# A change to a kernel

A Trainium2 kernel in raw Bass. Each change is traced through the code before it is run; then its result is given, and at the end why.

## The inputs

From the reference program:

~~~python
D_MODEL = 1024
BATCH = 1
SEQ = 512
DEPTH = 2
PLE_DIM = 256
MLA_HEADS = 8
MLA_NOPE = 64
MLA_ROPE = 32
MLA_V = 64
MLA_QK = MLA_NOPE + MLA_ROPE
MLA_Q_LORA = 384
MLA_KV_LORA = 128
ROPE_THETA = 10000.0
Q_BLOCK = 128
FNET_GROUPS = 4
GQA_Q_HEADS = 8
GQA_KV_HEADS = 2
GQA_GROUP = GQA_Q_HEADS // GQA_KV_HEADS
GQA_HEAD_DIM = 64
WINDOW = 128
WIN_BLOCK = 128
FFN_DIM = -(-8 * D_MODEL // (3 * 256)) * 256
RMS_EPS = 1e-6
IN_SPLITS = (MLA_Q_LORA, MLA_KV_LORA, MLA_ROPE,
             GQA_Q_HEADS * GQA_HEAD_DIM, GQA_KV_HEADS * GQA_HEAD_DIM, GQA_KV_HEADS * GQA_HEAD_DIM,
             D_MODEL, D_MODEL, D_MODEL)
IN_COLS = sum(IN_SPLITS)
DEPTH_2 = 1
CHUNK = 64
N_MEM = 256
BRANCH_WIDTH = 512
N_BRANCH = 3
LRU_WIDTH = BRANCH_WIDTH
LRU_BLOCKS = 8
LRU_BLOCK = LRU_WIDTH // LRU_BLOCKS
CONV_WIDTH = 4
LRU_C = 8.0
POOL_WIDTH = BRANCH_WIDTH
POOL_WINDOWS = (2, 4, 8, 16)
POOL_GROUPS = len(POOL_WINDOWS)
POOL_GROUP = POOL_WIDTH // POOL_GROUPS
ATT_HEADS = 8
def setup_inputs(seed=0):
    out = dict(first_inputs(seed))
    for name, value in second_inputs(seed + 1).items():
        if name != "x":
            out[name + "_2"] = value
    return out
def setup_inputs(seed=0):
    import zlib
    import numpy as np
    out = dict(_drawn_inputs(seed))
    spreads = {}
    factors = {'mla_q_norm': 3.863,
     'gqa_sink': 5.128,
     'g_mix_pre_2': 5.053,
     'lru_b_a_2': 8.0,
     'lru_b_x_2': 8.0,
     'pool_scale_2': 8.0,
     'b_gate_2': 8.0,
     'g_mix_post_2': 7.368,
     'g_mem_pre_2': 8.0,
     'g_mem_kv_2': 5.414,
     'g_mem_post_2': 28.584,
     'g_ffn_pre_2': 21.753,
     'g_ffn_post_2': 37.976}
    for name, (base, spread) in spreads.items():
        noise = np.random.default_rng([zlib.crc32(name.encode()), seed]).standard_normal(out[name].shape)
        drawn = base * np.exp(spread * noise) if base else spread * noise
        out[name] = __import__('jax').numpy.asarray(drawn.astype(out[name].dtype))
    for name, factor in factors.items():
        out[name] = (out[name] * factor).astype(out[name].dtype)
    return out
~~~

## The kernel

This version passes the check below. Parts that the changes do not touch are left out, as marked.

~~~python
from contextlib import ExitStack
import numpy as np
import concourse.bass as bass
from concourse import mybir
F32 = mybir.dt.float32
F32R = mybir.dt.float32r
I32 = mybir.dt.int32
ALU = mybir.AluOpType
ACT = mybir.ActivationFunctionType
AX_X = mybir.AxisListType.X
P = 128
S = 512
# ... lines 13 to 36 left out
BLK = 16
UC = BLK * P
# ... lines 39 to 50 left out
        at = m * (first + second)
# ... lines 52 to 60 left out
TILES = {
# ... lines 62 to 80 left out
def end_units(tiles):
    return [max(t) // BLK for t in tiles]
def beside(name, t, per):
    n = max(max(tile) for tile in TILES[name]) + 1
    return range(min(per * t, n), min(per * t + per, n))
HALF = S // 2
def cols(half):
    return slice(half * HALF, half * HALF + HALF)
# ... lines 89 to 94 left out
def releases(name):
# ... lines 96 to 101 left out
    tiles = TILES[name]
    units = max(max(t) for t in tiles) // BLK + 1
    out, parts = [], 0
    for u in range(units):
        if name == "dn":
            n, done = 2 * (u // 3) + 1, u % 3 == 2
        else:
            n = max(i for i, t in enumerate(tiles) if any(b // BLK == u for b in t))
            done = max(tiles[n]) // BLK == u
# ... lines 111 to 114 left out
def stage(name, A=0, **more):
    c = dict(more)
    if name in TILES or name in ("four1", "four2"):
# ... lines 118 to 120 left out
        c["T"] = {"four1": 16, "four2": 5, "z1b": 4, "ple": KD + NO_TILES}.get(name) or len(TILES[name])
# ... lines 122 to 147 left out
    at, out = dict.fromkeys(KINDS, 0), {}
# ... lines 149 to 175 left out
class Counts:
    def __init__(self, base, layer):
        self.base, self.layer = base, layer
    def at(self, kind, stage_name, n):
        return self.layer * TOTAL1[kind] + (self.base[stage_name][kind] + n)
    def raw(self, u):
        return (self.layer * (TOTAL1["U"] // 2) + (u // 2 + 1)) * 16
def block_kernel(nc, stream, xT, pT, memT, vec1, cst, pos, out):
    with ExitStack() as ctx:
# ... lines 185 to 188 left out
        raw = [sb(f"raw{i}", 8 * i, [UC]) for i in range(2)]
        w_hi = [sb(f"w_hi{i}", 16 + 8 * i, [UC], F32R) for i in range(2)]
        w_lo = [sb(f"w_lo{i}", 32 + 8 * i, [UC], F32R) for i in range(2)]
# ... lines 192 to 311 left out
        hi_ready = sem("hi_ready")
        lo_ready = sem("lo_ready")
# ... lines 314 to 414 left out
        def _(sp):
            for p in range(2):
                sp.dma_start(raw[p][:, :], stream[p]).then_inc(raw_ready[p], 16)
            for p in range(2):
                k = slice(p * KD // 2, (p + 1) * KD // 2)
                sp.dma_start(x[:, k, :], xT.rearrange("(k p) s -> p k s", p=P)[:, k, :]).then_inc(x_loaded[p], 16)
            with sp.Fori(1, UNITS_PADDED // 2) as i:
                for p in range(2):
                    sp.wait_ge(lo_ready, i * 2 + (p - 1))
                    sp.dma_start(raw[p][:, :], stream[bass.ds(i * 2 + p, 1)].rearrange("a p n -> (a p) n")).then_inc(raw_ready[p], 16)
# ... lines 425 to 427 left out
        def _(pe):
            def mac(ps, w, bb, ncol, xh, xl, start, stop, swap=False):
                return mac_at(ps, w_hi[w][:, bb * P:bb * P + ncol], w_lo[w][:, bb * P:bb * P + ncol], xh, xl, start, stop, swap)
# ... lines 431 to 438 left out
            def free_bank(c, st, n):
                t = c.base[st]["T"] + n
                if t >= 4 or c.base is BASE2:
                    pe.wait_ge(tile_free, c.at("T", st, n - 3))
                return bank[t % 4]
            def run(c, st, operand, first=0, last=None, width=S, after=None, together=False):
                tiles = TILES[st]
                u0 = c.base[st]["U"]
                ends = {}
                for n, t in enumerate(tiles):
                    for j, b in enumerate(t):
                        ends[b // BLK] = (n, j)
                seen = -1 if first == 0 else tiles[first - 1][-1] // BLK
                if together:
                    pe.wait_ge(lo_ready, c.at("U", st, 1))
                    seen, first = 0, 2
                    two = [free_bank(c, st, n)[:, 0:width] for n in range(2)]
                    for j in range(KD):
                        for n in range(2):
                            xh, xl, need = operand(n, j)
                            if need is not None:
# ... lines 460 to 463 left out
                    if after is not None:
                        after(1)
                for n in range(first, len(tiles) if last is None else last):
                    t = tiles[n]
                    ps = free_bank(c, st, n)[:, 0:width]
                    for j, b in enumerate(t):
                        u = b // BLK
                        if u > seen:
                            pe.wait_ge(lo_ready, c.at("U", st, u + 1))
                            seen = u
                        xh, xl, need = operand(n, j)
                        if need is not None:
                            pe.wait_ge(need[0], need[1])
                        mm = mac(ps, (u0 + u) % 2, b % BLK, P, xh, xl, j == 0, j == len(t) - 1)
# ... lines 478 to 481 left out
                    if after is not None:
                        after(n)
            def run_blocks(c, st, operand, blocks, width=S):
                for b in blocks:
                    u = b // BLK
                    n = [i for i, t in enumerate(TILES[st]) if b in t][0]
                    t = TILES[st][n]
# ... lines 489 to 491 left out
                    if b % BLK == 0:
                        pe.wait_ge(lo_ready, c.at("U", st, u + 1))
                    xh, xl, need = operand(n, j)
                    if need is not None:
                        pe.wait_ge(need[0], need[1])
                    mm = mac(bank[(c.base[st]["T"] + n) % 4][:, 0:width], (c.base[st]["U"] + u) % 2, b % BLK, P, xh, xl,
# ... lines 498 to 500 left out
                    elif b % BLK == BLK - 1:
                        mm.then_inc(part_done, 1)
            def down(c, a_need):
                st = "dn"
                u0 = c.base[st]["U"]
                for u in range(12):
                    pair, part = u // 3, u % 3
                    pe.wait_ge(lo_ready, c.at("U", st, u + 1))
# ... lines 509 to 522 left out
            def square_sum(ready, value, src, start, stop, ps=None):
                pe.wait_ge(ready, value)
                ps = SS_BANK if ps is None else ps
# ... lines 526 to 540 left out
            def attention(c, st, ready, also=None):
                a = ATT[st]
                items = items_of(a)
                for sem_, value in ready:
                    pe.wait_ge(sem_, value)
                def scores(t):
                    h, b = items[t]
# ... lines 548 to 550 left out
                for t in range(len(items) + LAG):
                    if t < len(items) and a["biased"]:
# ... lines 553 to 557 left out
                    elif t < len(items):
# ... lines 559 to 561 left out
                    if t >= LAG:
                        i = t - LAG
                        h, b = items[i]
# ... lines 565 to 578 left out
                    if also is not None:
                        also(t)
                if a["per_tile"] == 2:
                    values_of_pair(c, st, len(items) // 2 - 1)
                else:
                    values(c, st, a["heads"] - 1)
            def values_of_pair(c, st, q):
# ... lines 586 to 590 left out
                ks, at = a["keys"](b), slice(b * P, b * P + P)
# ... lines 592 to 604 left out
            def merge_operand(which, st, need=None):
                def operand(n, j):
# ... lines 607 to 609 left out
                    return xh, xl, need(j) if need is not None and n == 1 else None
# ... lines 611 to 613 left out
            def project(c, st, hi, lo, need):
                run(c, st, lambda n, j: (hi(j, slice(0, S)), lo(j, slice(0, S)), need(j) if n == 0 else None), last=4)
                u0, seen = c.base[st]["U"], TILES[st][3][-1] // BLK
                for half in range(2):
                    for two in range(2):
                        ps = free_bank(c, st, 4 + 2 * half + two)
                        for i in range(2):
                            t = TILES[st][4 + 2 * two + i]
                            for j, b in enumerate(t):
                                if b // BLK > seen:
                                    seen = b // BLK
                                    pe.wait_ge(lo_ready, c.at("U", st, seen + 1))
                                mm = mac(ps[:, cols(i)], (u0 + b // BLK) % 2, b % BLK, P, hi(j, cols(half)), lo(j, cols(half)),
# ... lines 627 to 630 left out
            def first_units(c, st, norm_st, before):
                u0 = c.base[st]["U"]
                for half in range(2):
                    at = cols(half)
                    for p in range(2):
                        if half == 0:
                            pe.wait_ge(lo_ready, c.at("U", st, p + 1))
# ... lines 638 to 649 left out
            def gate_up(c, before):
# ... lines 651 to 653 left out
                with pe.Fori(1, KF // 2) as i:
                    for p in range(2):
                        pe.wait_ge(lo_ready, c.at("U", st, p + 1) + i * 2)
# ... lines 657 to 662 left out
            def first_block(L):
                c = Counts(BASE1, L)
                norm(c, "norm1", 1)
                pe.wait_ge(lo_ready, c.at("U", "four1", 1))
# ... lines 667 to 678 left out
                def even_sum(ps, uh, ul, stop):
                    for t in range(ST):
                        w, n = u2 % 2, S if t == 0 else EPAD
                        wh, wl = w_hi[w][:, COS_AT[t]:COS_AT[t] + n], w_lo[w][:, COS_AT[t]:COS_AT[t] + EPAD]
# ... lines 683 to 690 left out
                def sines(g):
                    ps = bank[(c.base["four2"]["T"] + 1 + g) % 4][:, ODD:S]
                    w = (u2 + 1) % 2
                    for t in range(ST):
                        at = slice(ODD * t, ODD * t + ODD)
                        mm = mac_at(ps, w_hi[w][:, at], w_lo[w][:, at], U_hi[:, g, t, GH:GW], U_lo[:, g, t, GH:GW], False, t == ST - 1, swap=True)
                    return mm
                pe.wait_ge(lo_ready, c.at("U", "four2", 1))
# ... lines 699 to 705 left out
                pe.wait_ge(lo_ready, c.at("U", "four2", 2))
                for g in range(GROUPS):
                    sines(g).then_inc(tile_done, 1)
                for m in range(KD):
                    pe.wait_ge(lo_ready, c.at("U", "bm", m + 1))
# ... lines 711 to 716 left out
                    at = slice(m * P, m * P + P)
# ... lines 718 to 741 left out
                attention(c, "mla", [(tile_free, c.at("T", "uq", 16)), (kr_copied, c.layer + 1)],
                          lambda t: run_blocks(c, "z1b", normed, beside("z1b", t, 2)))
# ... lines 744 to 749 left out
                attention(c, "gqa", [(tile_free, c.at("T", "z1b", 4))], lambda t: run_blocks(c, "am", am, beside("am", t, 3)))
# ... lines 751 to 765 left out
            def after_z2(n):
# ... lines 767 to 771 left out
                for t in idx_items(n):
# ... lines 773 to 777 left out
                    r = slice(64 * (hh % 2), 64 * (hh % 2) + 64)
# ... lines 779 to 794 left out
            def mem_kv(t):
                run_blocks(c, "mk", mem_operand, beside("mk", t, 2), N_MEM)
                if 16 <= t < 32:
                    half, rows, j = (t - 16) // 8, (t - 16) % 8 // 4, t % 4
                    u = c.base["mv"]["U"] + half
                    if t % 8 == 0:
                        pe.wait_ge(lo_ready, c.at("U", "mv", half + 1))
# ... lines 802 to 826 left out
        def result_value(c, st, m):
            return c.layer * RR1["all"] + ((RR1 if c.base is BASE1 else RR2)[st] + m + 1)
        SPLIT_AT = {"dn": 1}
        SPLIT_LATER = {name: max(end_units(TILES[name])) for name in ("dn", "ple")}
        def unit_steps(st, evac, split, n_units=None):
# ... lines 832 to 837 left out
            else:
                ends = end_units(TILES[st])
# ... lines 840 to 846 left out
        def _(act):
            chain = {"n": 0, "base": 0}
            def link(ins):
                chain["n"] += 1
                ins.then_inc(achain, 1)
                act.wait_ge(achain, chain["base"] + chain["n"])
            def split_unit(c, st, u, extra=None):
                v = c.base[st]["U"] + u + 2
                if c.base is BASE2 and v >= TOTAL2["U"]:
                    return
                kind, n = releases(st)[u]
                act.wait_ge(tile_done if kind == "T" else part_done, c.at(kind, st, n))
                if c.base is BASE1 and 0 <= v - c.base["bm"]["U"] < KD:
                    act.wait_ge(halves_ready, c.layer * KD + (v - c.base["bm"]["U"] + 1))
                else:
                    act.wait_ge(raw_ready[v % 2], c.raw(v))
                if st == "four1":
                    nc.scalar.activation(w_hi[v % 2][:, 0:UC // 2], raw[v % 2][:, 0:UC // 2], ACT.Copy)
                    nc.scalar.activation(wm_hi[:, :], raw[v % 2][:, UC // 2:UC], ACT.Copy).then_inc(hi_ready, 1)
                else:
                    nc.scalar.activation(w_hi[v % 2][:, :], raw[v % 2][:, :], ACT.Copy).then_inc(hi_ready, 1)
            def stage_loop(c, st, evac):
                unit_steps(st, evac, lambda u: split_unit(c, st, u))
            def take_hi(c, st, n, a, dst, func=ACT.Copy, src=None, **kw):
                act.wait_ge(tile_done, c.at("T", st, n + 1))
                t = c.base[st]["T"] + n
                ps = bank[t % 4] if src is None else src(bank[t % 4])
                nc.scalar.activation(dst, ps[:, :] if src is None else ps, func, **kw).then_inc(act_took, 1)
# ... lines 875 to 892 left out
            def root(ss_stage, c, ss, width, features, slot=0, ps=None, dst=None):
                act.wait_ge(ss_done, c.at("SS", ss_stage, ss))
                ps = SS_BANK if ps is None else ps
                r = rstd[:, slot, 0:width] if dst is None else dst
# ... lines 897 to 899 left out
                if ss_stage in SPLIT_LATER:
                    split_unit(c, ss_stage, SPLIT_LATER[ss_stage])
# ... lines 902 to 904 left out
            def norm(c, st, which, ready, then=None):
# ... lines 906 to 908 left out
                if then is not None:
# ... lines 910 to 931 left out
            def project_norm(c, st, after, which, norm_st):
                units = len(HALVED[st])
                log_table()
                for n in range(4):
                    squares_of_psum(c, st, n)
                    if n == 3 or n == 1 and units == 4:
                        split_unit(c, st, n // 2 if units == 4 else 0)
# ... lines 939 to 941 left out
                for m in range(KD):
                    raw_half(c, norm_st, which, after, 0, m)
                    if m == 2:
                        half_squares(c, st, 6)
                        if units == 4:
                            split_unit(c, st, 2)
                half_squares(c, st, 7)
                half_root(c, st, 1, 6, HALF_RSTD[1][:, 0:HALF])
                split_unit(c, st, units - 1)
# ... lines 951 to 955 left out
            def merge(c, which, st, b_gate=None, extra=None):
                def evac(n):
                    m = n // 2
                    if n % 2 == 0:
                        act.wait_ge(tile_free, c.at("T", st, n - 2))
                        kw = {} if b_gate is None else {"bias": cc("b_gate", 8 * b_gate + m)}
# ... lines 962 to 971 left out
                    if n % 2 == 1 and extra is not None:
                        extra(m)
                stage_loop(c, st, evac)
            def attention(c, st, sink=False, also=None):
                a = ATT[st]
                items = items_of(a)
                def set_sink(t):
                    nc.scalar.activation(a["prob"][t % 4][:, 0:1], vv("sink", items[t][0]), ACT.Copy,
# ... lines 980 to 982 left out
                for t in range(len(items) + LAG):
                    if t >= LAG:
                        i = t - LAG
                        h, b = items[i]
# ... lines 987 to 995 left out
                    if t < len(items):
                        h, b = items[t]
# ... lines 998 to 1005 left out
                        if sink and t + 4 < len(items):
                            act.wait_ge(exp_done, c.at("I", st, t + 1))
                            set_sink(t + 4)
                    if t >= LAG:
                        h, b = items[t - LAG]
# ... lines 1011 to 1014 left out
                    if also is not None and t >= 1:
                        also(t - 1)
                output_hi(c, st, a["heads"] // a["per_tile"] - 1)
            def after_blocks(c, st, blocks, evac):
                for b in blocks:
                    for n, t in enumerate(TILES[st]):
                        if t[-1] == b:
                            evac(n)
                    if b % BLK == BLK - 1 or b == TILES[st][-1][-1]:
                        split_unit(c, st, b // BLK)
# ... lines 1025 to 1028 left out
            def gate_up(c):
# ... lines 1030 to 1032 left out
                split_unit(c, st, 0)
# ... lines 1034 to 1036 left out
                split_unit(c, st, 1)
# ... lines 1038 to 1040 left out
                with act.Fori(1, KF // 2) as i:
                    for p in range(2):
# ... lines 1043 to 1048 left out
                        act.wait_ge(raw_ready[v], c.raw(u0 + p + 2) + i * 16)
                        nc.scalar.activation(w_hi[v][:, :], raw[v][:, :], ACT.Copy).then_inc(hi_ready, 1)
# ... lines 1051 to 1057 left out
            for v in range(2):
                act.wait_ge(raw_ready[v], 16)
                nc.scalar.activation(w_hi[v][:, :], raw[v][:, :], ACT.Copy).then_inc(hi_ready, 1)
            def first_block(L):
# ... lines 1062 to 1119 left out
                attention(c, "mla", also=lambda t: after_blocks(c, "z1b", beside("z1b", t, 2), evac_z1b))
# ... lines 1121 to 1124 left out
                attention(c, "gqa", sink=True, also=lambda t: after_blocks(c, "am", beside("am", t, 3), gate_am))
# ... lines 1126 to 1136 left out
                split_unit(c, "pp", 0)
# ... lines 1138 to 1222 left out
            def evac_mem(t):
                after_blocks(c, "mk", beside("mk", t, 2), lambda n: take_hi(c, "mk", n, n, mk[:, n, :], src=lambda ps: ps[:, 0:N_MEM]))
# ... lines 1225 to 1227 left out
                if t in (23, 31):
                    split_unit(c, "mv", (t - 23) // 8)
            attention(c, "dsa", also=evac_mem)
            merge(c, 2, "cm", 2)
            project_norm(c, "wout", "post1", 2, "normh")
            for u in range(2):
                split_unit(c, "mq", u)
# ... lines 1235 to 1247 left out
        def _(dve):
            chain = {"n": 0, "base": 0}
            def link(ins):
                chain["n"] += 1
                ins.then_inc(vchain, 1)
                dve.wait_ge(vchain, chain["base"] + chain["n"])
            def split_unit(c, st, u):
                v = c.base[st]["U"] + u + 2
                if c.base is BASE2 and v >= TOTAL2["U"]:
                    return
                dve.wait_ge(hi_ready, c.at("U", st, u + 3))
                if st == "four1":
                    half = slice(0, UC // 2)
                    nc.vector.tensor_tensor(w_lo[v % 2][:, half], raw[v % 2][:, half], w_hi[v % 2][:, half].bitcast(F32), ALU.subtract)
                    nc.vector.tensor_tensor(wm_lo[:, :], raw[v % 2][:, UC // 2:UC], wm_hi[:, :].bitcast(F32), ALU.subtract).then_inc(lo_ready, 1)
                else:
                    low_part(v % 2)
                if c.base is BASE1 and 0 <= v + 1 - c.base["bm"]["U"] < KD:
                    fold_weights(c, v + 1)
            def fold_weights(c, v):
                one, other = raw[v % 2][:, UC // 2:3 * UC // 4], raw[v % 2][:, 3 * UC // 4:UC]
                dve.wait_ge(raw_ready[v % 2], c.raw(v))
                link(nc.vector.tensor_tensor(other, one, other, ALU.subtract))
                nc.vector.scalar_tensor_tensor(out=one, in0=one, scalar=2.0, in1=other, op0=ALU.mult, op1=ALU.subtract).then_inc(halves_ready, 1)
            def low_part(s):
                nc.vector.tensor_tensor(w_lo[s][:, :], raw[s][:, :], w_hi[s][:, :].bitcast(F32), ALU.subtract).then_inc(lo_ready, 1)
            def stage_loop(c, st, evac):
                unit_steps(st, evac, lambda u: split_unit(c, st, u))
            def ps_of(c, st, n):
                return bank[(c.base[st]["T"] + n) % 4]
            def take_lo(c, st, n, a, dst, hi, width=S):
                dve.wait_ge(act_took, c.at("A", st, a + 1))
                nc.vector.tensor_tensor(dst, ps_of(c, st, n)[:, 0:width], hi.bitcast(F32), ALU.subtract).then_inc(tile_free, 1)
# ... lines 1281 to 1289 left out
            def result_slot(c, st, m):
                r = c.base[st]["R"] + m
                if r >= 4 or c.base is BASE2:
# ... lines 1293 to 1302 left out
            def post(c, before, st, which, gain, src, also=None, lo=None, lo_now=KD):
                g = vv if which == 1 else cc
                dve.wait_ge(rms_ready, c.at("N", st, 1))
                for m in range(KD + 2):
# ... lines 1307 to 1311 left out
                    if m == SPLIT_AT[before]:
                        split_unit(c, before, SPLIT_LATER[before])
                    if also is not None:
                        also(m)
                    if lo is not None and 0 <= m - 2 < lo_now:
                        lo(m - 2)
                if lo is not None:
                    for m in range(lo_now, KD):
                        lo(m)
            def post_shared(c, before, st, which, gain, src):
                g = vv if which == 1 else cc
                dve.wait_ge(rms_ready, c.at("N", st, 1))
                for m in range(KD):
# ... lines 1325 to 1329 left out
                    ins = nc.vector.scalar_tensor_tensor(out=sg[:, m % 2, :], in0=src[:, m, :], scalar=g(gain, m),
                                                         in1=POST_RSTD[:, :], op0=ALU.mult, op1=ALU.mult)
                    if m % 2 == 0:
                        ins.then_inc(post_ready, 1)
                    else:
                        link(ins)
                        nc.vector.tensor_tensor(x[:, m, :], x[:, m, :], sg[:, m % 2, :], ALU.add).then_inc(x_summed, 1)
                split_unit(c, before, SPLIT_LATER[before])
            def raw_lo(c, st, which, half, m):
                g = (vv if which == 1 else cc)(RAW_NORMS[which, st], m)
                at = cols(half)
                dve.wait_ge(raw_hi, c.at("W", st, KD * half + m + 1))
                nc.vector.scalar_tensor_tensor(out=h_lo[:, m, at], in0=x[:, m, at], scalar=g, in1=h_hi[:, m, at].bitcast(F32),
                                               op0=ALU.mult, op1=ALU.subtract).then_inc(raw_split, 1)
            def add_squares(c, st, half):
                at = cols(half)
                dve.wait_ge(sq_ready, c.at("SQ", st, KD * half + KD))
                link(nc.vector.tensor_tensor(sq8[:, 0:4, at], sq8[:, 0:4, at], sq8[:, 4:8, at], ALU.add))
                nc.vector.tensor_tensor(sq8[:, 0:2, at], sq8[:, 0:2, at], sq8[:, 2:4, at], ALU.add).then_inc(sq_tree, 1)
            def half_out(c, st, n):
                half, two = (n - 4) // 2, n % 2
                dve.wait_ge(act_took, c.at("A", st, n + 1))
                nc.vector.tensor_copy(y[:, 4 + 2 * two:6 + 2 * two, cols(half)],
                                      ps_of(c, st, n)[:, :].rearrange("p (i s) -> p i s", i=2)).then_inc(tile_free, 1)
            def project_norm(c, st, after, which, gain, norm_st):
                units = len(HALVED[st])
                for n in range(4):
                    copy_out(c, st, n, n, y[:, n, :], lambda ps: ps[:, :])
                    if n == 3 or n == 1 and units == 4:
                        split_unit(c, st, n // 2 if units == 4 else 0)
                half_out(c, st, 4)
                half_out(c, st, 5)
                g = vv if which == 1 else cc
                for half in range(2):
                    at = cols(half)
                    if half == 1:
                        half_out(c, st, 7)
                        add_squares(c, norm_st, 0)
                    dve.wait_ge(rms_ready, c.at("N", after, half + 1))
                    for m in range(KD + 2):
                        if m < KD:
                            if m >= 2:
                                dve.wait_ge(x_ready, c.at("X", after, KD * half + m - 1) + KD // 2)
                            nc.vector.scalar_tensor_tensor(out=sg[:, m % 2, at], in0=y[:, m, at], scalar=g(gain, m),
                                                           in1=HALF_RSTD[half][:, 0:HALF], op0=ALU.mult, op1=ALU.mult).then_inc(post_ready, 1)
                        if m >= 2:
                            raw_lo(c, norm_st, which, half, m - 2)
                        if half == 0 and m == 4:
                            half_out(c, st, 6)
                            if units == 4:
                                split_unit(c, st, 2)
                        if half == 1 and m == 1:
                            split_unit(c, st, units - 1)
                add_squares(c, norm_st, 1)
            def merge(c, which, st, order, extra=None):
                merged = MERGED[which][0]
                def evac(n):
                    if n % 2 == 0:
                        return
                    m = n // 2
                    dve.wait_ge(act_took, c.at("A", st, m + 1))
                    dve.wait_ge(tile_done, c.at("T", st, n + 1))
                    ps = ps_of(c, st, n)
                    if st == "bm":
                        dve.wait_ge(odd_taken, c.layer * KD + (m + 1))
                        odd = sq[:, m % 2, :]
                        nc.vector.tensor_tensor(merged[:, m, 0:EVEN], ps[:, 0:EVEN], odd[:, 0:EVEN], ALU.add)
                        link(nc.vector.tensor_tensor(merged[:, m, S - 1:EVEN - 1:-1], ps[:, 1:EVEN - 1], odd[:, 1:EVEN - 1], ALU.subtract))
                        nc.vector.tensor_tensor(merged[:, m, :], merged[:, m, :], sg[:, m % 2, :], ALU.mult).then_inc(tile_free, 2)
                    elif order == 0:
                        nc.vector.tensor_tensor(merged[:, m, :], ps[:, :], sg[:, m % 2, :], ALU.mult).then_inc(tile_free, 2)
                    else:
                        r = rstd[:, m % 2, :]
                        nc.vector.tensor_tensor(r, ps[:, :], sg[:, m % 2, :], ALU.mult).then_inc(tile_free, 2)
                        dve.wait_ge(tile_free, c.at("T", st, n + 1))
                        if order == 1:
                            link(nc.vector.tensor_tensor(merged[:, m, :], merged[:, m, :], r, ALU.add))
                        else:
                            dst = result_slot(c, st, m)
                            nc.vector.tensor_tensor(dst, merged[:, m, :], r, ALU.add).then_inc(res_ready, 1)
                    if extra is not None:
                        extra(m)
                stage_loop(c, st, evac)
            def after_blocks(c, st, t, per, evac):
                for b in beside(st, t - 1, per) if t >= 1 else ():
# ... lines 1415 to 1423 stand in the diff
                taken = 0
                for t in range(len(items) + 2):
                    if t < len(items):
                        h, b = items[t]
                        n = len(a["keys"](b)) * P
                        dve.wait_ge(logits_done, c.at("I", st, t + 1))
                        src = SCORES[t % 2]
                        if a["biased"]:
                            if t >= 4:
                                dve.wait_ge(turned, c.at("I", st, t - 3))
                            src = a["prob"][t % 4]
                            tile, factor = bias(h, b)
                            lo = a.get("first", 0)
                            link(nc.vector.scalar_tensor_tensor(out=src[:, lo:lo + n], in0=tile, scalar=factor, in1=SCORES[t % 2][:, 0:n],
                                                                op0=ALU.mult, op1=ALU.add))
                            n += lo
                        if sink:
                            dve.wait_ge(sink_set, c.layer * len(items) + (t + 1))
                        link(nc.vector.reduce_max(st_max[:, t:t + 1], src[:, 0:n], AX_X))
                        nc.vector.tensor_scalar(st_neg[:, t:t + 1], st_max[:, t:t + 1], -a["scale"], None, ALU.mult).then_inc(shift_ready, 1)
                    if a["per_tile"] == 2 and t % 8 == 3 and 11 <= t < len(items):
                        output_lo(c, st, taken)
                        taken += 1
                    if 1 <= t <= len(items):
                        i = t - 1
                        h, b = items[i]
                        n = len(a["keys"](b)) * P
                        dve.wait_ge(exp_done, c.at("I", st, i + 1))
                        link(nc.vector.reciprocal(st_rec[:, i:i + 1], st_sum[:, i:i + 1]))
                        p = a["prob"][i % 4][:, a.get("first", 0):]
                        nc.vector.tensor_scalar(p[:, 0:n], p[:, 0:n], st_rec[:, i:i + 1], None, ALU.mult).then_inc(prob_ready, 1)
                        if a["per_tile"] == 1 and b == 2 and h >= 2:
                            output_lo(c, st, taken)
                            taken += 1
                    if also is not None:
                        also(t)
                while taken < a["heads"] // a["per_tile"]:
                    output_lo(c, st, taken)
                    taken += 1
            def output_lo(c, st, i):
                hi, lo = ATT[st]["o"](i)
                dve.wait_ge(o_hi_ready, c.at("O", st, i + 1))
                nc.vector.tensor_tensor(lo, VALUES[:, :], hi.bitcast(F32), ALU.subtract).then_inc(o_split, 1)
            def gate_up(c):
                st = "gu"
                t0, u0 = c.base[st]["T"], c.base[st]["U"]
                for half in range(2):
                    dve.wait_ge(rms_ready, c.at("N", "norm2", half + 1))
                    for p in range(2):
                        ps = ps_of(c, st, 2 * half + p)
                        dve.wait_ge(tile_done, c.at("T", st, 2 * half + p + 1))
                        nc.vector.tensor_tensor(sg[:, p, cols(half)], ps[:, cols(0)], rstd[:, 0, cols(half)], ALU.mult)
                        nc.vector.tensor_tensor(res[:, p, cols(half)], ps[:, cols(1)], rstd[:, 0, cols(half)], ALU.mult).then_inc(tile_free, 1)
                        if half == 1 and p == 0:
                            split_unit(c, st, 0)
                dve.wait_ge(tile_free, c.at("T", st, 4))
                for p in range(2):
                    dve.wait_ge(act_took, c.at("A", st, p + 1))
                    nc.vector.tensor_tensor(res[:, p, :], res[:, p, :], sg[:, p, :], ALU.mult).then_inc(gated, 1)
                dve.wait_ge(gated, c.at("G", st, 2))
                split_unit(c, st, 1)
                with dve.Fori(1, KF // 2) as i:
                    for p in range(2):
                        dve.wait_ge(tile_done, c.at("T", st, 2 * p + 1) + i * 4)
                        dve.wait_ge(lo_ready, c.at("U", st, p + 1) + i * 2)
                        nc.vector.tensor_tensor(sg[:, p, :], bank[(t0 + 2 * p) % 4][:, :], rstd[:, 0, :], ALU.mult).then_inc(tile_free, 1)
                        dve.wait_ge(tile_done, c.at("T", st, 2 * p + 2) + i * 4)
                        dve.wait_ge(res_split, c.at("R", st, p - 1) + i * 2)
                        nc.vector.tensor_tensor(res[:, p, :], bank[(t0 + 2 * p + 1) % 4][:, :], rstd[:, 0, :], ALU.mult).then_inc(tile_free, 1)
                        dve.wait_ge(tile_free, c.at("T", st, 2 * p + 2) + i * 4)
                        dve.wait_ge(act_took, c.at("A", st, p + 1) + i * 2)
                        nc.vector.tensor_tensor(res[:, p, :], res[:, p, :], sg[:, p, :], ALU.mult).then_inc(gated, 1)
                        dve.wait_ge(hi_ready, c.at("U", st, p + 3) + i * 2)
                        low_part((u0 + p) % 2)
            def project(c, st):
                stage_loop(c, st, lambda n: copy_out(c, st, n, n, y[:, n, :], lambda ps: ps[:, :]))
            def rotate(ps, dst, last):
                link(nc.vector.tensor_tensor(rope_t[0][64:96, :], ps[64:96, :], cs[64:96, :], ALU.mult))
                link(nc.vector.tensor_tensor(rope_t[1][64:96, :], ps[96:P, :], cs[96:P, :], ALU.mult))
                link(nc.vector.tensor_tensor(dst, rope_t[0][64:96, :], rope_t[1][64:96, :], ALU.add))
            dve.wait_ge(cst_loaded, 16)
            dve.wait_ge(pos_loaded, 16)
            link(nc.vector.tensor_copy(posf[:, :], pos_i[:, :]))
            r = slice(64, P)
            link(nc.vector.tensor_scalar(ang[0][r, :], posf[r, 0:S], cc("freq", 0, 64), None, ALU.mult))
            link(nc.vector.tensor_scalar(ang[1][r, :], ang[0][r, :], cc("phase", 0, 64), float(1 / (2 * np.pi)), ALU.add, ALU.mult))
            link(nc.vector.tensor_scalar(ang[1][r, :], ang[1][r, :], ROUND, None, ALU.add))
            link(nc.vector.tensor_scalar(ang[1][r, :], ang[1][r, :], -ROUND, None, ALU.add))
            link(nc.vector.scalar_tensor_tensor(out=ang[0][r, :], in0=ang[1][r, :], scalar=-TWO_PI_A, in1=ang[0][r, :], op0=ALU.mult, op1=ALU.add))
            link(nc.vector.scalar_tensor_tensor(out=ang[0][r, :], in0=ang[1][r, :], scalar=-TWO_PI_B, in1=ang[0][r, :], op0=ALU.mult, op1=ALU.add))
            link(nc.vector.scalar_tensor_tensor(out=ang[0][r, :], in0=ang[1][r, :], scalar=-float(TWO_PI_C), in1=ang[0][r, :], op0=ALU.mult, op1=ALU.add))
            link(nc.vector.tensor_scalar(ang[2][r, :], ang[0][r, :], cc("phase", 0, 64), 3.1415925, ALU.add, ALU.min))
            nc.vector.tensor_scalar(ang[2][r, :], ang[2][r, :], -3.1415925, None, ALU.max).then_inc(angle_ready, 1)
            dve.wait_ge(sin_ready, 1)
            link(nc.vector.tensor_scalar(cs[r, :], cs[r, :], cc("sign", 0, 64), None, ALU.mult))
            for v in range(2):
                dve.wait_ge(hi_ready, v + 1)
                low_part(v)
                if v == 0:
                    for half in range(2):
                        dve.wait_ge(x_loaded[half], 16)
                        dve.sem_inc(x_summed, KD // 4)
            start_steps = chain["n"]
            def first_block(L):
                c = Counts(BASE1, L)
                chain["n"], chain["base"] = 0, L * CHAIN_PER_LAYER + start_steps
                dve.wait_ge(vec_loaded, L * 16 + 16)
                norm(c, "norm1", 1)
                link(nc.vector.memset(sq[:, :, 0:EVEN:EVEN - 1], 0.0))
                for part in (ob_hi, ob_lo):
                    nc.vector.memset(part[:, :, EVEN:EVEN + 2].bitcast(F32), 0.0)
                def evac_four1(n):
                    g, t = n // ST, n % ST
                    m = slice(32 * g, 32 * g + 32)
                    dve.wait_ge(act_took, c.at("A", "four1", n + 1))
                    nc.vector.tensor_tensor(Um_lo[:, t, m], ps_of(c, "four1", n)[:, GW:UW], Um_hi[:, t, m].bitcast(F32), ALU.subtract)
                    take_lo(c, "four1", n, n, U_lo[:, g, t, :], U_hi[:, g, t, :], GW)
                stage_loop(c, "four1", evac_four1)
                def evac_four2(n):
                    if n == 0:
                        take_lo(c, "four2", 0, 0, mid_lo[:, :], mid_hi[:, 0:EPAD], EPAD)
                    else:
                        g, ps = n - 1, ps_of(c, "four2", n)
                        dve.wait_ge(act_took, c.at("A", "four2", n + 1))
                        nc.vector.tensor_tensor(ob_lo[:, g, 0:EVEN], ps[:, 0:EVEN], ob_hi[:, g, 0:EVEN].bitcast(F32), ALU.subtract)
                        nc.vector.tensor_tensor(ob_lo[:, g, EPAD + 1:], ps[:, EVEN:S], ob_hi[:, g, EPAD + 1:].bitcast(F32), ALU.subtract).then_inc(tile_free, 1)
                stage_loop(c, "four2", evac_four2)
                merge(c, 1, "bm", 0)
                def evac_z1(n):
                    if n < 4:
                        copy_out(c, "z1", n, n, cq[:, n, :], lambda ps: ps[:, :])
                    elif n == 4:
# ... lines 1556 to 1559 left out
                        for hd in range(MLA_HEADS):
                            ins = nc.vector.tensor_copy(k_a[hd // 4][64:P, hd % 4, :], kr[64:P, :])
                        ins.then_inc(kr_copied, 1)
# ... lines 1563 to 1597 left out
                attention(c, "mla", also=lambda t: after_blocks(c, "z1b", t, 2, evac_z1b))
# ... lines 1599 to 1612 left out
                attention(c, "gqa", alibi, sink=True, also=lambda t: after_blocks(c, "am", t, 3, add_am))
# ... lines 1614 to 1621 left out
                def x_lo(m):
# ... lines 1623 to 1625 left out
                    nc.vector.tensor_tensor(h_lo[:, m, :], x[:, m, :], h_hi[:, m, :].bitcast(F32), ALU.subtract).then_inc(raw_split, 1)
                post(c, "dn", "post2", 1, "ffn_post", y, free_pp, x_lo, 4)
                split_unit(c, "pp", 0)
# ... lines 1629 to 1647 left out
            def conv(j):
                link(nc.vector.tensor_scalar(ua[:, j, :], lx[:, j, :], cc("conv_w", 12 + j), cc("conv_b", j), ALU.mult, ALU.add))
                for back in range(1, 4):
                    ins = nc.vector.scalar_tensor_tensor(out=ua[:, j, back:S], in0=lx[:, j, 0:S - back], scalar=cc("conv_w", 4 * (3 - back) + j),
                                                         in1=ua[:, j, back:S], op0=ALU.mult, op1=ALU.add)
                    if back < 3:
                        link(ins)
                    else:
                        ins.then_inc(res_ready, 1)
            def pool(g):
# ... lines 1658 to 1667 left out
                nc.vector.scalar_tensor_tensor(out=dst, in0=src[:, PADW:PADW + S], scalar=1.0 / POOL_W[g], in1=pz[:, g, PADW:PADW + S],
                                               op0=ALU.mult, op1=ALU.subtract).then_inc(res_ready, 1)
                dve.wait_ge(res_ready, result_value(c, "z2", 4 + g))
            def add_idx(t):
# ... lines 1672 to 1676 left out
                if hh == 0:
                    ins = nc.vector.tensor_scalar(score[:, b, 0:w], sq[:, t % 2, 0:w], wsc[:, b, hh:hh + 1], None, ALU.mult)
                else:
                    dve.wait_ge(idx_added, t)
                    ins = nc.vector.scalar_tensor_tensor(out=score[:, b, 0:w], in0=sq[:, t % 2, 0:w], scalar=wsc[:, b, hh:hh + 1],
                                                         in1=score[:, b, 0:w], op0=ALU.mult, op1=ALU.add)
                ins.then_inc(idx_added, 1)
# ... lines 1684 to 1695 left out
            def evac_z2(n):
# ... lines 1697 to 1713 left out
                else:
                    dst = {8: ki, 22: kk}.get(n)
                    copy_out(c, "z2", n, 0, qd[:, n - 18, :] if dst is None else dst[:, :], lambda ps: ps[:, :], wait_act=False)
# ... lines 1717 to 1724 left out
            def evac_lru(n):
                dve.wait_ge(act_took, c.at("A", "lru", n + 1))
                if n < 4:
                    nc.vector.scalar_tensor_tensor(out=yb_lo[:, n, :], in0=ps_of(c, "lru", n)[:, :], scalar=cc("pool", n),
                                                   in1=yb_hi[:, n, :].bitcast(F32), op0=ALU.mult, op1=ALU.subtract).then_inc(tile_free, 1)
# ... lines 1730 to 1761 left out
            def evac_mem(t):
# ... lines 1763 to 1768 left out
                if t in (25, 33):
                    split_unit(c, "mv", (t - 25) // 8)
            attention(c, "dsa", lambda h, b: (score[:, b, 0:(b + 1) * P], 1.0), also=evac_mem)
            merge(c, 2, "cm", 2)
            project_norm(c, "wout", "post1", 2, "mix_post", "normh")
            for half in range(2):
                dve.wait_ge(rms_ready, c.at("N", "normh", half + 1))
                for p in range(2):
                    dve.wait_ge(tile_done, c.at("T", "mq", 2 * half + p + 1))
                    for g in range(2):
                        ins = nc.vector.tensor_tensor(mq[:, 2 * p + g, cols(half)], ps_of(c, "mq", 2 * half + p)[:, cols(g)],
                                                      rstd[:, 0, cols(half)], ALU.mult)
                    ins.then_inc(tile_free, 1)
            for u in range(2):
                split_unit(c, "mq", u)
# ... lines 1784 to 1789 left out
        def _(pool):
            def split_lo(c, st, m, dst, src, hi):
                pool.wait_ge(res_hi, c.at("R", st, m + 1))
                nc.gpsimd.tensor_tensor(dst, src, hi.bitcast(F32), ALU.subtract).then_inc(res_split, 1)
# ... lines 1794 to 1803 left out
            def gate_up(c):
                with pool.Fori(0, KF // 2) as i:
                    for p in range(2):
                        pool.wait_ge(res_hi, c.at("R", "gu", p + 1) + i * 2)
                        nc.gpsimd.tensor_tensor(a_lo[:, bass.ds(i * 2 + p, 1), :].rearrange("p a s -> p (a s)"), res[:, p, :],
                                                a_hi[:, bass.ds(i * 2 + p, 1), :].rearrange("p a s -> p (a s)").bitcast(F32),
                                                ALU.subtract).then_inc(res_split, 1)
# ... lines 1811 to 1842 left out
            with pool.Fori(0, DEPTH) as L:
# ... lines 1844 to 1852 left out
                nc.gpsimd.tensor_tensor(p_lo[:, :, :], p_f[:, :, :], p_hi[:, :, :].bitcast(F32), ALU.subtract).then_inc(p_split, 1)
# ... lines 1854 to 1874 left out
def lay_out(inputs):
    f32 = np.float32
    stream = np.zeros((UNITS_PADDED, P, UC), f32)
    at = [0]
    def put(blocks):
        for i, b in enumerate(blocks):
            if b is not None:
                j = i % BLK
                stream[at[0] + i // BLK, :, j * P:(j + 1) * P] = b
        at[0] += -(-len(blocks) // BLK)
    def cut(w, k, lo, n=P):
# ... lines 1886 to 1919 left out
    def token_units(w):
        two = np.zeros((P, 2 * UC), f32)
        for t in range(ST):
            r = slice(t * P, t * P + P)
            two[:, COS_AT[t]:COS_AT[t] + EVEN] = tok_cos[r, 0:EVEN]
            two[:, UC + ODD * t:UC + ODD * (t + 1)] = tok_sin[r, 0:ODD]
        for g in range(GROUPS):
            two[32 * g, UC + UC // 2:2 * UC] = w[g * GW + GH]
        return [two[:, j * P:j * P + P] for j in range(2 * BLK)]
# ... lines 1929 to 1980 left out
    for name, width in sizes.items():
# ... lines 1982 to 2060 left out
def kernel(**inputs):
# ... lines 2062 to 2064 left out
    arrays = lay_out({k: np.asarray(v) for k, v in inputs.items()})
    feed, args = {}, []
    for name, a in arrays.items():
# ... lines 2068 to 2073 left out
~~~

## The check

Each version is built for the chip and then run in the instruction-level simulator with its race detector on. The run must end, and the outputs must be finite and agree with the reference within bounds. A version can fail by a data race, a semaphore race, a deadlock, NaN or inf, wrong values, a read of memory that it has not written, or a refusal by the build. The simulator fills memory that was never written with NaN and refuses most reads of bytes that still belong to an earlier tile. The race detector takes semaphore waits and drains, with what follows from them, as order. Queue order serves between TensorE's matmuls and transposes, except in the row-tile case below; on another engine it does not order a compute instruction's write after an earlier compute instruction's read, whatever the distance. It also counts as data races, when nothing orders them, two engines on one PSUM bank and 32-partition quadrant, reads included; two matmuls from different row tiles of one tiling mode into one bank and quadrant; and two Pool instructions in which different Q7 cores both read or both write the same 16 partitions, the cores being counted from each operand's start partition. A wait on an engine's compute instruction covers its earlier compute instructions. Most reads of SBUF or PSUM bytes last written under another tensor's name are refused, padding included.

## Change 1, to the kernel above

~~~diff
--- before.py
+++ after.py
@@ -1415,9 +1415,17 @@
                     for n, tile in enumerate(TILES[st]):
                         if tile[-1] == b:
                             evac(n)
-                for b in beside(st, t - 2, per) if t >= 2 else ():
-                    if b % BLK == BLK - 1 or b == TILES[st][-1][-1]:
-                        split_unit(c, st, b // BLK)
+                for piece in range(2):
+                    for b in beside(st, t - 2 - piece, per) if t >= 2 + piece else ():
+                        if b % BLK == BLK - 1 or b == TILES[st][-1][-1]:
+                            split_piece(c, st, b // BLK, piece)
+            def split_piece(c, st, u, piece):
+                v = c.base[st]["U"] + u + 2
+                dve.wait_ge(hi_ready, c.at("U", st, u + 3))
+                at = slice(piece * UC // 2, (piece + 1) * UC // 2)
+                ins = nc.vector.tensor_tensor(w_lo[v % 2][:, at], raw[v % 2][:, at], w_hi[v % 2][:, at].bitcast(F32), ALU.subtract)
+                if piece == 1:
+                    ins.then_inc(lo_ready, 1)
             def attention(c, st, bias=None, sink=False, also=None):
                 a = ATT[st]
                 items = items_of(a)
~~~

### Trace

1. The diff, in its order.
- Hunk line a: in the DVE `after_blocks`, the loop over `beside(st, t - 2, per)` that called `split_unit` becomes a loop over `piece` 0 and 1, with `beside(st, t - 2 - piece, per)`.
- Hunk line b: new `split_piece` subtracts one half of a weight unit. It reads `raw[v % 2]` and `w_hi[v % 2]`, writes `w_lo[v % 2]`, waits on `hi_ready`, and increments `lo_ready` only for `piece == 1`.
- Printed callers: `z1b` (per 2) inside attention `mla`, and `am` (per 3) inside attention `gqa`.

2. Are the operands legal and is the split complete? UC = 16 * 128 = 2048. `piece * UC // 2` gives 0:1024 and 1024:2048, so both halves together cover the old range. The instruction is the old `tensor_tensor` subtract on VectorE, SBUF to SBUF, with the same `bitcast`. No new buffer appears. This closes.

3. What did `split_unit` do that `split_piece` does not? It returned early for BASE2; both callers that are printed are in `first_block`, which uses BASE1. It had a `four1` form, which is neither caller. It called `fold_weights` when v + 1 lies in the eight `bm` units. In `first_block`, `merge(c, 1, "bm", 0)` precedes `evac_z1` and both attentions, so v is past `bm`. These omissions close.

4. Can a half be overwritten or read between the pieces? SP reloads raw on `sp.wait_ge(lo_ready, i * 2 + (p - 1))`: unit w needs count w - 1, the split of unit w - 2. With the increment on piece 1, the wait covers piece 0 as an earlier DVE instruction. PE's wait on `lo_ready` likewise covers both. ACT rewrites `w_hi` of that slot only after a later release by PE. Where both pieces are issued, the order holds.

5. Is every piece 1 issued? The DVE attention loop is `for t in range(len(items) + 2)`, with `also(t)` each trip. Eight heads and four query blocks of 128 in 512 positions give 32 items, so t runs 0 to 33. Piece 0 reaches step index 33 - 2 = 31. Piece 1 reaches only 33 - 3 = 30. A unit whose last block lies in step 31 gets piece 0 but no piece 1 and no `lo_ready`.

6. Does `am` end in step 31? `TILES["am"]` is left out, so its size comes from the shapes. A merge has a gate tile and a value tile per m (`m = n // 2`, `at = m * (first + second)`), with eight m. The gate contracts D_MODEL = 1024, eight blocks. The MLA output is 8 * 64 = 512 wide, four blocks. That gives 8 * 12 = 96 blocks, 0 to 95, in 6 units. With per 3, block 95 is in `beside("am", 31, 3)` = 93..95. The old code reached it at t = 33, the last trip.

7. The trips for `am` by hand. Unit 0 ends at block 15, step 5: piece 0 at t = 7, piece 1 at t = 8. Unit 2 ends at block 47, step 15: t = 17 and 18. Unit 4 ends at block 79, step 26: t = 28 and 29. Unit 5 ends at block 95, step 31: piece 0 at t = 33, piece 1 would need t = 34, which does not exist. For `z1b`, three tiles at eight blocks per tile suggest 24 blocks, last step 11, with piece 1 at t = 14; its exact list is left out.

8. What follows from the missing increment? Let U be `am`'s first unit. Unit 5 was to split v = U + 7. DVE's count stays at U + 7 where U + 8 is due. A hang at once? PE asks for U + 8 when it reaches unit U + 7. ACT can split U + 8 once U + 6 is released: its raw load needs count U + 7, which is met. DVE's later split of U + 8 then raises the count to U + 8, and PE may go on with the second half of `w_lo` stale for U + 7. So an immediate stop is not certain; the count instead stays one short.

9. Does any later place need two units before the first is released? PE's `first_units` does: in `half == 0`, for p in 0, 1, it runs `pe.wait_ge(lo_ready, c.at("U", st, p + 1))`. The DVE side for `gu` is `gate_up`: for half 0 it waits `tile_done` of tile 1, then of tile 2, and `split_unit(c, st, 0)` comes only at `half == 1 and p == 0`.

10. Counting there, with G the first `gu` unit. Before `gate_up`, the DVE splits belonging to all earlier stages reach units G and G + 1, so the full count would be G + 2. One is missing, so it is G + 1. PE passes p = 0 and stops at p = 1, which wants G + 2. DVE waits for `tile_done` at tile 2, which PE produces only after that wait. The next DVE `lo_ready` increment, unit G + 2, stands behind that wait in DVE's in-order queue. Neither moves.

11. Can another increment come? Printed `lo_ready` increments are DVE's `low_part`, the `four1` form and `split_piece`; none belongs to another engine. A stage between `am` and `gu` could stop even earlier, as PE may there too want a unit before DVE splits the next one; those stages are partly left out, but it would be the same failure.

12. Could a race be reported sooner on the stale half? The shifted PE read of `w_lo` for U + 7 follows a DVE increment later than piece 0, and the older bytes of the other half were written by an earlier, covered DVE instruction. The raw reload of U + 9 wants count U + 8, also after piece 0. The bytes are initialised under the same name. No unordered access or NaN shows; wrong numbers would form, but the run does not end.

13. Weighing: the halves themselves are ordered and legal. The fault is the extra trip that piece 1 needs, which the 34-trip loop lacks for the last `am` unit. The unseen tile list is the one reservation; the 96 blocks follow from the widths. The forecast is a hang, by `gate_up` of the first layer at the latest, with PE on `lo_ready` and DVE on `tile_done`.

Verdict before the run: it deadlocks (chance of passing: 6 in 100).

### Result

The version deadlocked.

~~~text
DeadlockException: Deadlock detected!
simulate(): machine quiescent with 43 timeline(s) still parked — deadlock:
  core 0 I-10192: parked on SemWait { wait: SyncWait { sync_type: semaphore, id: 104, ant_name: Some("tile_done"), wait_mode: sem_ge_reg, wait_value: None, wait_reg: Some("Activation_tmp_10189") }, receive_overhead_ns: 8 }
  core 0 I-13935: parked on SemWait { wait: SyncWait { sync_type: semaphore, id: 106, ant_name: Some("act_took"), wait_mode: sem_ge_reg, wait_value: None, wait_reg: Some("DVE_tmp_13932") }, receive_overhead_ns: 7 }
  core 0 I-16247: parked on SemWait { wait: SyncWait { sync_type: semaphore, id: 110, ant_name: Some("post_ready"), wait_mode: sem_ge_reg, wait_value: None, wait_reg: Some("Pool_tmp_16244") }, receive_overhead_ns: 35 }
  core 0 I-16747: parked on SemWait { wait: SyncWait { sync_type: semaphore, id: 103, ant_name: Some("lo_ready"), wait_mode: sem_ge_reg, wait_value: None, wait_reg: Some("SP_tmp_193") }, receive_overhead_ns: 0 }
  core 0 I-3300: parked on SemWait { wait: SyncWait { sync_type: semaphore, id: 103, ant_name: Some("lo_ready"), wait_mode: sem_ge_reg, wait_value: None, wait_reg: Some("PE_tmp_3297") }, receive_overhead_ns: 29 }
[cut]
~~~

## Trying a fix

Steps 5 to 7 found it: `am` unit 5 gets no piece 1. PE is parked on `lo_ready`, Activation on `tile_done`, DVE on `act_took`, likely step 11's earlier stop; the message is cut. A repair must supply trip 34 after the loop, keeping both halves; `z1b` receives it too.

~~~diff
--- before.py
+++ after.py
@@ -1605,4 +1605,5 @@
                         pass_on(c, "z1b", 2)
                 attention(c, "mla", also=lambda t: after_blocks(c, "z1b", t, 2, evac_z1b))
+                after_blocks(c, "z1b", len(items_of(ATT["mla"])) + 2, 2, evac_z1b)
                 copy_out(c, "z1b", 3, 0, vc[:, :, :], lambda ps: ps[:, :].rearrange("p (t d) -> p t d", t=ST), wait_act=False)
                 def alibi(h, b):
@@ -1620,4 +1621,5 @@
                                                             op0=ALU.mult, op1=ALU.add))
                 attention(c, "gqa", alibi, sink=True, also=lambda t: after_blocks(c, "am", t, 3, add_am))
+                after_blocks(c, "am", len(items_of(ATT["gqa"])) + 2, 3, add_am)
                 merge(c, 1, "cm", 2)
                 project_norm(c, "wout", "post1", 1, "mix_post", "norm2")
~~~

At index 34 the evacuation and piece 0 ranges lie past block 95 and are empty; piece 1 reaches blocks 93 to 95 and raises `lo_ready`. The call uses no `link`, so chain counts stay. It now follows the last `output_lo` calls, whose printed producers need no later weight unit. The remaining risk is a left-out dependence there or a race between halves, which looks small. Chance of passing: 90 in 100.

The patched version passed the check.

The run confirms the added calls and reports no race. The patch cures the fault: piece 1 and its increment are issued, though after the last `output_lo` calls. "A repair must supply trip 34" is too strong: trip 33 could issue both pieces of the last unit. Block 95 rests on left-out lists. By step 7's guessed list the `z1b` call issues nothing; no run tested it alone. The patched version was not run on a chip.

## Why change 1 failed

The deciding rule, that a wait for a count needs every increment it counts, is in the code's own waits. Before the change, `beside(st, t - 2, per)` reached step 31 on the loop's last trip and issued the whole subtract with its increment. The stop is likely at `half_out(c, st, 5)` in `project_norm`: with four units, PE wants the fourth for that tile while one count is missing. A chip would hang too, for the increment is absent from DVE's instruction stream; not run.

The trace in hindsight. Steps 5 to 7 decided it, and the patched version adds the trip they found missing. Step 13's "DVE on `tile_done`" is false for this run: DVE is parked on `act_took`, which fits the earlier `project_norm`, where DVE's next split waits behind `half_out`. Steps 9 and 10 thus work out a later stop, though step 11 left an earlier one open. Step 6's 96 blocks, and step 7's 24 for `z1b`, rest on left-out lists. Step 3's "both callers" covers printed callers only. The failing run settles that the missing count ends in a hang before any race report; it leaves the exact parked line likely, not named.

To carry over. When work inside a software-pipelined loop is delayed by one more trip, compute the last index each delayed part reaches against the last item of every caller, above all where the late part carries the semaphore increment.
